# A change to a kernel

A Trainium2 kernel in Tile. Each change is traced through the code before it is run; then its result is given, and at the end why.

## The inputs

From the reference program:

~~~python
D_MODEL = 1024
BATCH = 1
SEQ = 256
DEPTH = 2
CHUNK = 64
Q_BLOCK = 128
ROPE_THETA = 500000.0
HEAD_DIM = 64
MLA_HEADS = 8
DIFF_HEADS = 4
FOX_HEADS = 4
D_MIX = (MLA_HEADS + DIFF_HEADS + FOX_HEADS) * HEAD_DIM
MLA_Q_RANK = 384
MLA_KV_RANK = 256
MLA_NOPE = 64
MLA_ROPE = 32
MLA_V = HEAD_DIM
DIFF_QK = HEAD_DIM // 2
DIFF_V = HEAD_DIM
DIFF_ROT = DIFF_QK // 4
DIFF_W = DIFF_HEADS * HEAD_DIM
FOX_W = FOX_HEADS * HEAD_DIM
IN_SPLITS = (MLA_Q_RANK, MLA_KV_RANK, MLA_ROPE,
             DIFF_W, DIFF_W, DIFF_W,
             FOX_W, FOX_W, FOX_W, FOX_HEADS)
IN_COLS = MLA_Q_RANK + MLA_KV_RANK + MLA_ROPE + 3 * DIFF_W + 3 * FOX_W + FOX_HEADS
N_EXPERTS = 16
N_GROUPS = 4
GROUP_SIZE = N_EXPERTS // N_GROUPS
TOP_K = 2
D_EXPERT = 512
DEEPNORM_ALPHA = (2 * DEPTH) ** 0.25
DEEPNORM_BETA = (8 * DEPTH) ** -0.25
LN_EPS = 1e-5
RMS_EPS = 1e-6
NEG_INF = -1e30
F32 = jnp.float32
DEPTH_2 = 1
QBLK = 128
EPS = 1e-6
REC_HEADS = 4
REC_DK = 128
REC_DV = 128
ATT_HEADS = 8
def setup_inputs(seed=0):
    out = dict(first_inputs(seed))
    for name, value in second_inputs(seed + 1).items():
        if name != "x":
            out[name + "_2"] = value
    return out
def setup_inputs(seed=0):
    import zlib
    import numpy as np
    out = dict(_drawn_inputs(seed))
    spreads = {}
    factors = {'mla_q_norm_g': 8.0,
     'mla_kv_norm_g': 3.451,
     'diff_lam_k1': 3.684,
     'diff_subln_g': 2.792,
     'norm1_g_2': 3.137,
     'norm2_g_2': 5.682,
     'lb_logits_2': 6.311,
     'rec_out_g_2': 8.0,
     'q_norm_g_2': 8.0,
     'k_norm_g_2': 8.0,
     'idx_k_norm_g_2': 3.944,
     'idx_k_norm_b_2': 5.08,
     'attn_out_g_2': 8.0,
     'b_rg_2': 6.687,
     'b_re_2': 8.0}
    for name, (base, spread) in spreads.items():
        noise = np.random.default_rng([zlib.crc32(name.encode()), seed]).standard_normal(out[name].shape)
        drawn = base * np.exp(spread * noise) if base else spread * noise
        out[name] = jnp.asarray(drawn.astype(out[name].dtype))
    for name, factor in factors.items():
        out[name] = (out[name] * factor).astype(out[name].dtype)
    return out
~~~

## The kernel

This version passes the check below. Parts that the changes do not touch are left out, as marked.

~~~python
import math
from contextlib import ExitStack
import numpy as np
import concourse.bass as bass
import concourse.tile as tile
from concourse import mybir
from concourse._compat import with_exitstack
F32 = mybir.dt.float32
F32R = mybir.dt.float32r
BF = mybir.dt.bfloat16
I32 = mybir.dt.int32
U8 = mybir.dt.uint8
# ... lines 13 to 17 left out
D = 1024
P = 128
# ... lines 20 to 30 left out
LATE = (3, 21), (3, 20)
# ... lines 32 to 34 left out
MOE_SEQ = ("wwwqwwwwwwrryxrbwwwwbbwwwwwwwwwrrrbwwwwbbwwwwwwwwwrrrbwwwwbbwwwwwwwwwrrrbwwwwbbwwwwwwwwwwwwwwwwr",
# ... lines 36 to 38 left out
ADA_MX, ADA_TR = ((0, 1, 2, 3), (4, 6, 7, 8, 9), (11,)), (5, 10)
LEVELS = (1, 2, 4, 8, 16, 32, 64)
HALVES = (slice(0, P), slice(P, 3 * P))
class Net:
# ... lines 43 to 45 left out
    def __init__(self, ctx, tc, A, out, dbg=None, stop=None):
# ... lines 47 to 49 left out
        self.cp = en(tc.tile_pool(name="cp", bufs=1))
        self.wp = en(tc.tile_pool(name="wp", bufs=self.NW))
        self.rp = en(tc.tile_pool(name="rp", bufs=self.NR))
        self.bp = en(tc.tile_pool(name="bp", bufs=self.NB))
        self.mp = en(tc.tile_pool(name="mp", bufs=2))
        self.sp = en(tc.tile_pool(name="sp", bufs=2))
        self.pp = en(tc.tile_pool(name="pp", bufs=2, space=bass.MemoryType.PSUM))
        self.dp = en(tc.tile_pool(name="dp", bufs=1, space=bass.MemoryType.DRAM))
# ... lines 58 to 60 left out
    def ps(self, name, tag):
        return self.pp.tile([P, 512], F32, name=name, tag=tag)
    def big(self, shape, name, dt=F32):
        return self.bp.tile(shape, dt, name=name, tag="b")
    def m4(self, shape, name, dt=F32):
        return self.mp.tile(shape, dt, name=name, tag="m4", bufs=3)
    def m2(self, shape, name, dt=F32):
        return self.mp.tile(shape, dt, name=name, tag="m2", bufs=5)
    def m1(self, shape, name, dt=F32):
        return self.mp.tile(shape, dt, name=name, tag="m1", bufs=6)
# ... lines 71 to 94 left out
    def evac(self, out, in_, scale=None, bias=None, eng=None):
        nc = self.nc
        if eng is None:
            eng = "av"[self.flip % 2]
            self.flip += 1
        if eng == "a":
            if bias is not None:
                nc.scalar.activation(out, in_, AF.Identity, bias=bias, scale=1.0 if scale is None else scale)
            else:
                nc.scalar.activation(out, in_, AF.Copy, scale=1.0 if scale is None else scale)
        else:
            if scale is None and bias is None:
                nc.vector.tensor_copy(out, in_)
            elif bias is None:
                nc.vector.tensor_scalar(out, in_, scale, None, op0=ALU.mult)
            else:
                nc.vector.tensor_scalar(out, in_, scale, bias, op0=ALU.mult, op1=ALU.add)
    def loads(self):
# ... lines 113 to 151 left out
    def consts2(self):
        nc, A, cp, c = self.nc, self.A, self.cp, self.c
        ident = c["ident"]
# ... lines 155 to 158 left out
        for n, src in (("identb", ident), ("fmask", msk[:, 0:P]), ("cmask", msk[:, P:2 * P]), ("tri", msk[:, 2 * P:])):
# ... lines 160 to 179 left out
    def rope_tables(self):
        nc, c = self.nc, self.c
        rot = self.r4("rot")
        for j, n in enumerate(("m", "d")):
# ... lines 184 to 193 left out
    def rope_again(self):
# ... lines 195 to 197 left out
        for j, n in enumerate(("Cm", "Sm", "Cd", "Sd")):
            c[n] = rot[:, j]
    def lambdas(self):
        nc, c, cp, sp = self.nc, self.c, self.cp, self.sp
# ... lines 202 to 214 left out
    def ln_scale(self, st, eng):
        nc, sp = self.nc, self.sp
        mv = sp.tile([P, 2], F32, name="mv")
        nc.vector.bn_aggr(mv, st)
        rs = sp.tile([P, 1], F32, name="rs")
        nm = sp.tile([P, 1], F32, name="nm")
# ... lines 221 to 230 left out
    def ln_apply(self, srcs, sc, xn_i, eng="av"):
        rs, nm = sc
        for j in range(2):
            self.evac(xn_i[:, :, j * 64:(j + 1) * 64], srcs[j].rearrange("t (q k) -> t k q", k=8), rs, nm, eng[j])
    def to_T(self, xn, hT, g, b, i, tag="t"):
        nc = self.nc
        for k4 in range(2):
            pt = self.ps("pt", tag)
            for k in range(4):
                nc.tensor.transpose(pt[:, k * P:(k + 1) * P], xn[:, 4 * k4 + k, :], self.c["ident"])
            for k in range(4):
                kk = 4 * k4 + k
                self.evac(hT[:, kk, i * P:(i + 1) * P], pt[:, k * P:(k + 1) * P], g[:, kk:kk + 1], b[:, kk:kk + 1],
                          "av"[k4])
    def ln_in(self):
        c = self.c
        xn = self.big([P, 2, 8, P], "xn")
        hT = self.big([P, 8, S], "hT")
# ... lines 249 to 257 left out
        for i in range(2):
            self.to_T(xn[:, i], hT, c["ln_in_g"], c["ln_in_b"], i, "ts"[i])
        for i in range(2):
            self.hl_tile(hT, hp, i)
        self.rope_angle(0, self.nc.vector)
        self.rope_reduce()
        return hT, hp
# ... lines 265 to 270 left out
    def proj(self, ps, w, hT, c0, m, nk=8):
        for k in range(nk):
            self.nc.tensor.matmul(ps, w[:, k, c0:c0 + m], hT[:, k, :], start=(k == 0), stop=(k == nk - 1))
    def hl_tile(self, x, parts, i):
        nc = self.nc
        hi, lo = parts
        t = slice(i * P, (i + 1) * P)
        for j in range(2):
            k = slice(4 * j, 4 * j + 4)
            nc.scalar.activation(hi[:, k, t], x[:, k, t], AF.Copy)
# ... lines 281 to 285 left out
    def wahead(self, upto, eng=None):
        nc = self.nc
        while self.wi < min(upto, len(self.wq)):
# ... lines 289 to 291 left out
            nc.scalar.activation(wr[:, 0], src, AF.Copy)
# ... lines 293 to 304 left out
    def proj3(self, n, parts, outs, eng=None, tok=False):
        xs = parts
# ... lines 307 to 320 left out
    def tok3(self, n, parts, outs, eng=None):
        yield from self.proj3(n, parts, [(ps, i * P, P, first) for ps, i, first in outs], eng, True)
    def spill(self, hT, i, scale, name, eng=None, tag="t"):
        t = self.m4([P, D], "xs")
        self.to_tok(hT, t, i, scale, eng, tag)
# ... lines 326 to 328 left out
    def unspill(self, ds, name):
        x = self.big([P, 2, D], name)
        for i, d in enumerate(ds):
            self.nc.sync.dma_start(x[:, i, :], d)
        return x
    def rope(self, src, tab, npart, half, scale):
        nc = self.nc
        C, Sg = self.c["C" + tab], self.c["S" + tab]
        if half == 16:
            mask = [(i + 16) % 32 for i in range(32)]
        else:
            mask = [i + 4 if i < 4 else (i - 4 if i < 8 else i) for i in range(32)]
        raw = self.m1([P, S], "rraw")
        nc.scalar.activation(raw[:npart], src, AF.Copy, scale=scale)
        xs = self.m1([P, S], "rxs")
        nc.vector.stream_shuffle(xs[:npart], raw[:npart], mask)
# ... lines 345 to 347 left out
    def scores(self, ps, q, k, mask):
        nc = self.nc
        nc.tensor.matmul(ps[:, 0:P], q[:, 0:P], k[:, 0:P], start=True, stop=False, skip_group_check=True)
        nc.tensor.matmul(ps[:, P:3 * P], q[:, P:S], k, start=False, stop=mask is None, skip_group_check=True)
        if mask is not None and mask.shape[1] == P:
            nc.tensor.matmul(ps.rearrange("p (a b) -> p a b", a=2)[:, :, 0:P], self.c["identb"],
                             mask[:, None, :].to_broadcast([P, 2, P]), start=False, stop=True, skip_group_check=True)
        elif mask is not None:
            nc.tensor.matmul(ps[:, 0:384], self.c["identb"], mask, start=False, stop=True, skip_group_check=True)
    def softmax(self, sc, E):
        nc, sp = self.nc, self.sp
        nm = sp.tile([P, 2], F32, name="nm2", bufs=4)
        sm = sp.tile([P, 2], F32, name="sm2", bufs=4)
        for i, s in enumerate(HALVES):
            nc.vector.reduce_max(nm[:, i:i + 1], sc[:, s], axis=AX.X, negate=True)
            nc.scalar.activation(E[:, s], sc[:, s], AF.Exp, bias=nm[:, i:i + 1], accum_out=sm[:, i:i + 1])
        r = sp.tile([P, 2], F32, name="r2", bufs=4)
# ... lines 365 to 369 left out
    def transp(self, E):
        nc = self.nc
        t = self.ps("ptp", "t")
        for j in range(3):
            nc.tensor.transpose(t[:, j * P:(j + 1) * P], E[:, j * P:(j + 1) * P], self.c["ident"])
        PT = self.m2([P, 384], "PT")
        self.evac(PT, t[:, :384])
        return PT
    def pv(self, po, heads):
        for j in range(2):
            for e, (PT, *v) in enumerate(heads):
# ... lines 381 to 398 left out
    def units(self, nheads, q, k, mask, v, finish, soft=None, norm=None):
        st = {}
        def mk(g):
            def fS():
                ps = self.ps("s", "s")
                self.scores(ps, q(g), k(g), mask)
# ... lines 405 to 432 left out
    def to_tok(self, hT, x, i, scale, eng=None, tag="t"):
        v = x.rearrange("t (q k) -> t k q", k=8)
        for k4 in range(2):
            pt = self.ps("pxt", tag)
            for k in range(4):
                self.nc.tensor.transpose(pt[:, k * P:(k + 1) * P], hT[:, 4 * k4 + k, i * P:(i + 1) * P],
                                         self.c["ident"])
            self.evac(v[:, 4 * k4:4 * k4 + 4, :], pt.rearrange("t (k q) -> t k q", k=4), scale, eng=eng)
# ... lines 441 to 444 left out
    def mixer_loads(self, l):
        pw = self.A["p_w_in"][l]
        W = {}
# ... lines 448 to 456 left out
        for n, src, shape in order:
            W[n] = self.wload(src, shape, "w_" + n)
        W["ada"] = self.ada_loads(ADA_MX[l][:ADA_1[l]])
        W["wo"] = self.out_loads(self.A["p_w_out"][l], OUT[0][0], OUT[0][1])
        return W
# ... lines 462 to 469 left out
    def mixer(self, l, hT, parts, W, ada, mid, tr, load):
# ... lines 471 to 485 left out
        for j in range(2):
            self.proj(pc[j][:, :S], W["w0"], hT, j * P, P)
# ... lines 488 to 496 left out
        xd = [self.spill(hT, i, ALPHA, f"xd{l}") for i in range(2)]
# ... lines 498 to 501 left out
        for _ in self.proj3("w1", parts, [(pc[j][:, :S], j * P, P, True) for j in range(2)]):
# ... lines 503 to 508 left out
        for _ in self.proj3("w2", parts, [(pk[0:36, :S], 128, 36, True), (pc[:, :S], 0, P, True)]):
# ... lines 510 to 519 left out
        def diff_qk(n, dst, sc):
            pd = self.ps("pd", "a")
            yield from self.proj3(n, parts, [(pd[:, j * S:(j + 1) * S], j * P, P, j == 0) for j in range(2)])
# ... lines 523 to 526 left out
        def tok(n, dst):
            pv = self.ps("ptok", "a")
            yield from self.tok3(n, parts, [(pv[:, i * S:(i + 1) * S], i, i == 0) for i in range(2)])
            self.evac(dst.rearrange("p i f -> p (i f)"), pv)
            yield
        fox = {}
        def fox_cum():
            QKf = fox["QKf"] = self.big([P, 2, 4, S], "QKf")
            pcu = self.ps("pcu", "a")
            for h in range(4):
                nc.tensor.matmul(pcu[32 * h:32 * h + 32, :S], c["ident"][r4, 32 + h:33 + h].to_broadcast([4, 32]), ffs[r4],
# ... lines 538 to 545 left out
        def fox_qk(n, t, sc):
            pd = self.ps("pfq", "a")
            yield from self.proj3(n, parts, [(pd[:, j * S:(j + 1) * S], j * P, P, j == 0) for j in range(2)])
            for j in range(4):
                h = slice(j % 2 * 64, j % 2 * 64 + 64)
                self.evac(fox["QKf"][0:64, t, j, :], pd[h, j // 2 * S:j // 2 * S + S], sc)
# ... lines 552 to 554 left out
        xt = []
        def filler():
# ... lines 557 to 559 left out
            for step in FILL[l]:
# ... lines 561 to 571 left out
                elif step == "a":
                    W["ada"] += self.ada_loads(ADA_MX[l][ADA_1[l]:])
                elif step in "123456789":
                    load(int(step))
                elif step == "x":
                    xt.append(self.unspill(xd, "xres"))
                    W["wo"] += self.out_loads(self.A["p_w_out"][l], OUT[0][0], OUT[0][2])
# ... lines 579 to 581 left out
                else:
# ... lines 583 to 585 left out
                    for n in range(2):
                        self.out_mm(acc[i][n], oT, W["wo"], i, n, cc[i], cc[i] + 1)
# ... lines 588 to 601 left out
        fill = filler()
# ... lines 603 to 606 left out
        for j in range(2):
            pr = self.ps("pr", "o")
            self.proj(pr[:, :S], W["uqr"], cq, j * P, P, 3)
# ... lines 610 to 613 left out
        for hp in range(4):
            pq = self.ps("pq", "s")
            self.proj(pq[:, :S], W["uqn"], cq, hp * P, P, 3)
            for h in range(2):
                self.evac(Qm[0:64, 2 * hp + h, :], pq[h * 64:(h + 1) * 64, :S])
            pk = self.ps("pk", "t")
            self.proj(pk[:, :S], W["ukv"], ckv, hp * P, P, 2)
            for h in range(2):
                self.evac(Km[0:64, 2 * hp + h, :], pk[h * 64:(h + 1) * 64, :S])
            if hp in KMC:
                j = KMC.index(hp)
                nc.scalar.activation(Km[64:96, 4 * j:4 * j + 4, :], kr[0:32, None, :].to_broadcast([32, 4, S]), AF.Copy)
# ... lines 626 to 628 left out
        for i in range(2):
            pv = self.ps("pvm", "o")
            for k in range(2):
                nc.tensor.matmul(pv, ckv[:, k, i * P:(i + 1) * P], W["ukv"][:, k, 512:1024], start=(k == 0),
                                 stop=(k == 1))
            self.evac(vm[:, i].rearrange("p h e -> p (h e)"), pv)
        oT = self.big([P, 8, S], "oT")
        def fin_m(pair, po):
            self.evac(oT[:, pair, :], po[:, :S])
# ... lines 638 to 669 left out
        def fin_f(pair, po):
            self.evac(oT[:, 6 + pair, :], po[:, :S])
# ... lines 672 to 674 left out
        next(fill)
        self.pipe(un, fill, PER, EXT)
        for _ in fill:
            pass
        self.dbg(f"oT{l}", oT)
        xt, wo = xt[0], W["wo"]
# ... lines 681 to 684 left out
        for n in range(2):
            self.add_stats(xt, acc[0][n], 0, n, st)
        self.ln_rest(xt, 0, self.ln_scale(st, "p"), xn)
        st = self.stats()
        for n in range(2):
            a = acc[1][n] if acc[1] else self.ps("pout", "s")
            self.out_mm(a, oT, wo, 1, n, cc[1], 8)
            self.add_stats(xt, a, 1, n, st)
        sc = self.ln_scale(st, "p")
        mid(xn)
        self.ln_rest(xt, 1, sc, xn)
        return xn
    def stats(self):
        return self.sp.tile([P, 2, 6], F32, name="st", bufs=3)
    def add_stats(self, xt, a, i, n, st):
        h = xt[:, i, n * 512:(n + 1) * 512]
        self.nc.vector.tensor_add(h, h, a)
        self.nc.vector.bn_stats(st[:, n, :], h)
    def ln_rest(self, xt, i, sc, xn, eng="av"):
        self.ln_apply([xt[:, i, n * 512:(n + 1) * 512] for n in range(2)], sc, xn[:, i], eng)
    def split(self, xn, parts, i):
        nc = self.nc
        hi, lo = parts
        nc.scalar.activation(hi[:, i], xn[:, i], AF.Copy)
        nc.gpsimd.tensor_tensor(lo[:, i], xn[:, i], hi[:, i].bitcast(F32), op=ALU.subtract)
    def router_mm(self, hT, w, n, pr, i):
        for k in range(8):
            self.nc.tensor.matmul(pr[:, i * n:(i + 1) * n], hT[:, k, i * P:(i + 1) * P], w[:, k, :],
                                  start=(k == 0), stop=(k == 7))
    def router1(self, pr):
        nc, c, sp = self.nc, self.c, self.sp
# ... lines 716 to 728 left out
        mask, _ = self.pick(gs.rearrange("p (i g) -> p i g", i=2), bi, t)
        def gates():
            g = bi
            nc.vector.tensor_tensor(g, sc, mask, op=ALU.mult)
# ... lines 733 to 737 left out
        return mask, gates
# ... lines 739 to 747 left out
    def pick(self, gs, val, t):
        nc, c, sp = self.nc, self.c, self.sp
# ... lines 750 to 759 left out
        mask = sp.tile([P, 2, 16], BF, name="p_mask", bufs=1)
        nc.vector.tensor_tensor(mask.rearrange("p i (g j) -> p i g j", g=4),
                                rk[:, :, None, :].to_broadcast([P, 2, 4, 4]),
                                ing[:, :, :, None].to_broadcast([P, 2, 4, 4]), op=ALU.is_lt)
        return mask, xs
    def moe_loads(self, W, SEQ, late):
        order = [x for pr in range(9) for x in ((pr, 0), (pr, 1), (pr - 1, 2)) if 0 <= x[0] < 8]
        seq = [(pr, n, e, h) for pr, n in order for h in range(2) for e in range(2)]
        jobs = list(range(len(seq)))
        if late:
            jobs.insert(late[1], jobs.pop(late[0]))
        w, srcs = {}, {}
        def load(upto):
            if isinstance(upto, tuple):
                upto = 4 * order.index(upto) + 4
            for j in jobs[len(w):max(upto, len(w))]:
                pr, n, e, h = seq[j]
                src = W(2 * pr + e)[n]
                if n < 2:
                    src, m, name = src.rearrange("(p k) f -> p k f", k=8)[:, 4 * h:4 * h + 4, :], 4, "we"
                else:
                    src, m, name = src.rearrange("(c p) f -> p c f", p=P)[:, 2 * h:2 * h + 2, :], 2, "wd"
                t, k = [], 0
                for pool in PARTS.get(SEQ[j], SEQ[j]):
                    d = k + m // {"w": 1, "b": 1, "r": 2, "4": 2, "2": 4}[pool]
                    srcs[j] = src[:, k:d, :]
                    t.append(self.wload(srcs[j], [d - k, src.shape[2]], name, pool))
                    k = d
                w[seq[j]] = [x[:, k, :] for x in t for k in range(x.shape[1])]
                srcs[j] = t[-1], srcs[j]
        def lend():
            js = [j for j in range(16) if SEQ[j] == "w"][-2:]
            return [x for j in js for x in w[seq[j]]], [srcs[j] for j in js]
        def use(pr, n):
            return [w[pr, n, e, 0] + w[pr, n, e, 1] for e in range(2)]
        return load, use, lend
    def moe(self, blk, loads, parts, g, b, mask, gates_fn, W, yacc, colscale, last, fill=iter(())):
        nc, c, sp = self.nc, self.c, self.sp
        hi, lo = parts
        pp = self.ps("ppos", "o")
        nc.tensor.matmul(pp[:, 0:16], c["tri"], mask[:, 0, :], start=True, stop=True)
        nc.tensor.matmul(pp[:, 16:32], c["onesb"], mask[:, 0, :], start=True, stop=False)
        nc.tensor.matmul(pp[:, 16:32], c["tri"], mask[:, 1, :], start=False, stop=True)
        po1 = sp.tile([P, 2, 16], F32, name="m_po", bufs=1)
        nc.vector.tensor_tensor(po1, pp[:, :32].rearrange("p (i e) -> p i e", i=2), mask, op=ALU.mult)
        Gq, xT = {}, {}
        def onehot(q):
            G = Gq[q] = self.m2([P, 2, 4, 64], "G", F32R)
            for i in range(2):
                nc.vector.tensor_tensor(
                    G[:, i], c["it1"][:, None, 0:64].to_broadcast([P, 4, 64]),
                    po1[:, i, 4 * q:4 * q + 4][:, :, None].to_broadcast([P, 4, 64]), op=ALU.is_equal)
        def gather(q):
            x = xT[q] = self.big([P, 8, 256], "xT")
            for k in range(8):
                pg = self.ps("pg", "st"[k % 2])
                n = 0
                for i in range(2):
                    for part in (hi, lo):
                        nc.tensor.matmul(pg[:, :256], part[:, i, k, :], Gq[q][:, i].rearrange("p e s -> p (e s)"),
                                         start=(n == 0), stop=(n == 3))
                        n += 1
                self.evac(x[:, k, :], pg[:, :256], g[:, k:k + 1], b[:, k:k + 1], "av"[k % 2])
        onehot(0)
        pc = self.ps("pcnt", "o")
        nc.tensor.matmul(pc[0:1, 0:16], c["onesb"][:, 0:1], mask[:, 0, :], start=True, stop=False)
        nc.tensor.matmul(pc[0:1, 0:16], c["onesb"][:, 0:1], mask[:, 1, :], start=False, stop=True)
        cnt = sp.tile([1, 1], F32, name="m_cnt", bufs=1)
        nc.vector.reduce_max(cnt, pc[0:1, 0:16], axis=AX.X)
        flag = sp.tile([1, 1], I32, name="m_flag", bufs=1)
        nc.vector.tensor_scalar(flag, cnt, 64.5, None, op0=ALU.is_gt)
        gather(0)
        for _ in fill:
            pass
        gates = gates_fn()
        nc.scalar.preload_act_table_set("silu_and_others")
        gov = sp.tile([P, 2, 16], F32, name="m_gov", bufs=1)
        nc.gpsimd.tensor_scalar(gov, po1, 64.5, None, op0=ALU.is_gt)
        nc.gpsimd.tensor_tensor(gov, gov, gates, op=ALU.mult)
        gt17 = sp.tile([P, 2, 17], F32, name="m_g17", bufs=1)
        nc.vector.tensor_copy(gt17[:, :, 0:16], gates)
        nc.vector.tensor_copy(gt17[:, :, 16:17], c["tid"][:, :, None])
        load, use, lend = loads
        load(MOE_FIRST[blk])
        self.overflow(parts, g, b, W, flag, gov, yacc, colscale, *lend())
        load((0, 2))
        st = [{} for _ in range(8)]
        def expand(pr, n):
            x, o = xT[pr // 2], (pr % 2) * 128
            pz = self.ps("pz", "a")
            w = use(pr, n)
            for k in range(8):
                for e in range(2):
                    nc.tensor.matmul(pz[64 * e:64 * e + 64, :], x[:, k, o + 64 * e:o + 64 * e + 64], w[e][k],
                                     start=(k == 0), stop=(k == 7), skip_group_check=True)
            if n == 0:
                sil = st[pr]["sil"] = self.m2([P, 512], "sil")
                nc.scalar.activation(sil, pz, AF.Silu)
                if pr == 7 and colscale is None:
                    nc.scalar.preload_act_table_set(TABLES)
            else:
                a = st[pr]["a"] = self.m2([P, 512], "act")
                nc.vector.tensor_mul(a, st[pr].pop("sil"), pz)
        def slots(pr):
            G = Gq[pr // 2]
            p17 = self.ps("p17", "o")
            for i in range(2):
                nc.tensor.matmul(p17[:, 0:17], G[:, i, 2 * (pr % 2):2 * (pr % 2) + 2, :].bitcast(F32), gt17[:, i, :],
                                 start=(i == 0), stop=(i == 1))
            s17 = sp.tile([P, 17], F32, name="m_s17", bufs=2)
            nc.vector.tensor_copy(s17, p17[:, 0:17])
            GT = st[pr]["GT"] = self.m1([P, S], "GT", F32R)
            nc.vector.tensor_scalar(GT, c["it1"], s17[:, 16:17], None, op0=ALU.is_equal)
            ge = st[pr]["ge"] = sp.tile([P, 1], F32, name="m_ge", bufs=3)
            for e in range(2):
                nc.gpsimd.tensor_scalar(ge[64 * e:64 * e + 64], s17[64 * e:64 * e + 64, 2 * pr + e:2 * pr + e + 1],
                                        1.0, None, op0=ALU.mult)
        def turn(pr):
            a = st[pr].pop("a")
            pa = self.ps("pa", "t")
            for f in range(4):
                nc.tensor.transpose(pa[:, f * P:(f + 1) * P], a[:, f * P:(f + 1) * P], c["ident"])
            aT = st[pr]["aT"] = self.m2([P, 4, P], "aT")
            nc.scalar.activation(aT.rearrange("p f t -> p (f t)"), pa, AF.Copy)
        def shrink(pr):
            aT, ge, w = st[pr].pop("aT"), st[pr].pop("ge"), use(pr, 2)
# ... lines 886 to 888 left out
            py = [self.ps("py", "o") for n in range(2)]
# ... lines 890 to 892 left out
            for n, f in order:
                for e in range(2):
                    nc.tensor.matmul(py[n][64 * e:64 * e + 64, :], aT[:, f, 64 * e:64 * e + 64],
                                     w[e][f][:, n * 512:(n + 1) * 512], start=(f == 0), stop=(f == 3),
                                     skip_group_check=True)
            for n in range(2):
                s = slice(n * 512, (n + 1) * 512)
                if colscale is None:
                    nc.scalar.activation(yh[:, s], py[n], AF.Copy, scale=ge)
                    nc.vector.scalar_tensor_tensor(yl[:, s], py[n], ge, yh[:, s].bitcast(F32), op0=ALU.mult,
                                                   op1=ALU.subtract)
                else:
                    yf = self.m2([P, 512], "yf")
                    nc.vector.scalar_tensor_tensor(yf, py[n], ge, colscale[:, s], op0=ALU.mult, op1=ALU.mult)
                    nc.scalar.activation(yh[:, s], yf, AF.Copy)
                    nc.vector.tensor_tensor(yl[:, s], yf, yh[:, s].bitcast(F32), op=ALU.subtract)
        def scatter(pr):
            GT = st[pr].pop("GT")
            ys = st[pr].pop("y")
            order = [(i, n) for n in range(2) for i in range(2)]
            if pr == 7:
                order.sort()
            for (i, n), tag in zip(order, "aass"):
                s = slice(n * 512, (n + 1) * 512)
                pt = self.ps("psc", tag)
                for j, y in enumerate(ys):
                    nc.tensor.matmul(pt, GT[:, i * P:(i + 1) * P], y[:, s], start=(j == 0), stop=(j == 1),
                                     skip_group_check=True)
                nc.vector.tensor_tensor(yacc[:, i, s], yacc[:, i, s], pt, op=ALU.add)
                if pr == 7:
                    last(i, n)
        for pr in range(8):
            expand(pr, 0)
            expand(pr, 1)
            if pr > 0:
                shrink(pr - 1)
            slots(pr)
            turn(pr)
            if pr in GATHER:
                gather(GATHER.index(pr) + 1)
            if pr > 0:
                scatter(pr - 1)
            if pr % 2 == 0 and pr < 6:
                onehot(pr // 2 + 1)
            load((min(pr + 1, 7), 2))
            self.ada_step()
        shrink(7)
        scatter(7)
    def overflow(self, parts, g, b, W, flag, gov, yacc, colscale, places, again):
        nc, c = self.nc, self.c
        v = nc.values_load(flag[0:1, 0:1], min_val=0, max_val=1)
# ... lines 944 to 992 stand in the diff
    def prep2(self):
        nc, c, cp, sp = self.nc, self.c, self.cp, self.sp
        t = self.scratch("prep")
        e = t([8])
        nc.scalar.activation(e, c["ccol"], AF.Exp, scale=-1.0)
        nc.gpsimd.tensor_scalar(e, e, 1.0, None, op0=ALU.add)
        nc.vector.reciprocal(e, e)
        cz = c["cz"] = cp.tile([P, 8], F32, name="cz")
        nc.gpsimd.tensor_tensor(cz, c["ccol"], e, op=ALU.mult)
        m = t([4])
        nc.vector.tensor_tensor(m, c["lbl"][:, 0, :], c["lbl"][:, 1, :], op=ALU.max)
        ex = t([2, 4])
        nc.gpsimd.tensor_tensor(ex, c["lbl"], m[:, None, :].to_broadcast([P, 2, 4]), op=ALU.subtract)
        nc.scalar.activation(ex, ex, AF.Exp)
        nc.gpsimd.tensor_tensor(m, ex[:, 0, :], ex[:, 1, :], op=ALU.add)
        nc.vector.reciprocal(m, m)
        lb = c["lb"] = cp.tile([P, 4], F32, name="lb")
        om = c["lb1"] = cp.tile([P, 4], F32, name="lb1")
        nc.gpsimd.tensor_tensor(lb, ex[:, 0, :], m, op=ALU.mult)
        nc.gpsimd.tensor_scalar(om, lb, -1.0, 1.0, op0=ALU.mult, op1=ALU.add)
        nc.gpsimd.tensor_scalar(c["aqg"], c["aqg"], 0.125, None, op0=ALU.mult)
        self.mcol = cp.tile([P, 6, 8], F32, name="mcol")
        self.t5i = self.m2([32, 384], "t5")
        nc.scalar.dma_start(self.t5i, self.A["k_t5"])
    def tables2(self):
        nc, c, cp = self.nc, self.c, self.cp
        pb = self.ps("pb", "o")
        nc.tensor.matmul(pb[0:8, 0:384], c["relb"][0:32, :], self.t5i, start=True, stop=True)
        sb = self.m2([8, 384], "t5b")
        nc.vector.tensor_copy(sb, pb[0:8, 0:384])
# ... lines 1023 to 1034 left out
    def ada(self, blocks, W, tag="t", late=False):
        nc, c = self.nc, self.c
        def rows(j):
            pa = self.ps("pada", tag)
            for k4 in range(2):
                w = W[2 * j + k4]
                for k in range(4):
                    nc.tensor.matmul(pa[32 * k:32 * k + 32, :], c["cz"][:, 4 * k4 + k:4 * k4 + k + 1].to_broadcast([P, 32]), w[:, k, :],
                                     start=(k4 == 0), stop=(k4 == 1), tile_position=(0, 32 * k), skip_group_check=True)
            return pa
        def keep(b, part):
# ... lines 1046 to 1049 left out
            nc.scalar.dma_start(self.adad[seg][:, n * 512:(n + 1) * 512], part[::32, :])
            if whole:
                self.adaq += [lambda: None, lambda: self.column(seg)]
        for j, b in enumerate(blocks):
            self.ada_step()
            pa = rows(j)
            if late:
                yield
            part = self.m2([P, 512], "part")
            nc.scalar.activation(part, pa, AF.Copy)
            keep(b, part)
# ... lines 1061 to 1067 left out
    def total(self, seg):
        nc, c = self.nc, self.c
        r = self.adac[seg]
        o = self.mcol[:, seg, :]
# ... lines 1072 to 1078 left out
    def row_out(self, seg):
        d = self.dp.tile([P, 8], F32, name=f"mrow{seg}")
        self.nc.scalar.dma_start(d, self.mcol[:, seg, :])
        return d
    def row_in(self, d, name):
        g = self.m4([P, D], name)
        self.nc.scalar.dma_start(g, bass.AP(tensor=d.tensor, offset=d.offset, ap=[[0, P], [1, D]]))
        return g
    def mixer2_loads(self):
        pw = self.A["p_w_in_2"]
        W = {}
        o = 0
        for n, w in WIN2_TILES:
            if n == ADA_AT:
                W["ada"] = self.ada_loads(ADA_MX[2])
            W[n] = self.wload(pw[:, o:o + 8 * w].rearrange("p (k f) -> p k f", k=8), [8, w], "w2_" + n)
            o += 8 * w
        W["wo"] = self.out_loads(self.A["p_w_out_2"], OUT[1][0], OUT[1][1])
        return W
    def square2(self, hT, sq, i):
        t = slice(i * P, (i + 1) * P)
        for j in range(2):
            self.nc.scalar.activation(sq[:, 4 * j:4 * j + 4, t], hT[:, 4 * j:4 * j + 4, t], AF.Square)
    def rms2(self, hT, sq, parts, fill):
        nc, c = self.nc, self.c
        hi, lo = parts
# ... lines 1105 to 1113 left out
        for _ in fill:
            pass
        def low(k):
            nc.vector.scalar_tensor_tensor(lo[:, k, :], xa[:, k, :], self.mcol[:, 0, k:k + 1], hi[:, k, :].bitcast(F32),
                                           op0=ALU.add, op1=ALU.subtract)
        for k in range(8):
            nc.vector.scalar_tensor_tensor(xa[:, k, :], hT[:, k, :], self.mcol[:, 1, k:k + 1], r, op0=ALU.mult, op1=ALU.mult)
            nc.scalar.activation(hi[:, k, :], xa[:, k, :], AF.Identity, bias=self.mcol[:, 0, k:k + 1])
# ... lines 1122 to 1124 left out
    def mixer2(self, xT, hT, W, load):
        nc, c, sp = self.nc, self.c, self.sp
# ... lines 1127 to 1131 left out
        def proj2(n, ps):
            for _ in self.proj3(n, hT, [(ps[:, j * S:(j + 1) * S], j * P, P, j == 0) for j in range(2)]):
# ... lines 1134 to 1137 left out
        def iq_p(j):
            ps = self.ps("piq", "a")
            proj2(f"iq{j}", ps)
            self.evac(flat(iq, j), ps)
        def ik_p():
            ps = self.ps("pik", "a")
            for _ in self.proj3("ik", hT, [(ps[0:72, :S], 0, 72, True)]):
                pass
            ik = ikt[:, 0]
            for h in range(2):
                self.evac(ik[64 * h:64 * h + 64], ps[0:64, :S], eng="av"[h])
            iwT = self.m1([P, S], "iwT")
            nc.vector.tensor_scalar(iwT[64:72], ps[64:72, :S], 8 ** -0.5, 0.125, op0=ALU.mult, op1=ALU.mult)
            iw = sp.tile([P, 16], F32, name="iw", bufs=1)
            def steps():
                pw = self.ps("piw", "o")
                for i in range(2):
                    nc.tensor.transpose(pw[:, i * 8:(i + 1) * 8], iwT[64:72, i * P:(i + 1) * P],
                                        c["ident"][64:72, 64:72])
# ... lines 1157 to 1182 left out
        def six():
            for h in range(8):
# ... lines 1185 to 1189 left out
                for i, s in enumerate(HALVES):
# ... lines 1191 to 1200 left out
        def topk():
            for rd in range(8):
                for i, s in enumerate(HALVES):
                    m8 = sp.tile([P, 8], F32, name=f"m8{i}")
# ... lines 1205 to 1212 left out
        def mod():
            yield from self.ada(ADA_MX[2], W["ada"])
# ... lines 1215 to 1260 left out
        for j, e in enumerate(lfs):
# ... lines 1262 to 1266 left out
        nc.scalar.dma_start(TT, bass.AP(tensor=self.t5.tensor, offset=self.t5.offset + 127,
# ... lines 1268 to 1287 left out
        def proj_tok(n, dst, eng=None):
            pv = [self.ps("ptk", "a") for i in range(2)]
            for j in range(2):
                for _ in self.tok3(f"{n}{j}", hT, [(pv[i][:, j * 256:(j + 1) * 256], i, j == 0) for i in range(2)], eng):
# ... lines 1292 to 1294 left out
            for i in range(2):
                self.evac(dst[:, i, :], pv[i], eng="a")
# ... lines 1297 to 1312 left out
        fill = fill_qk()
        for j in range(2):
# ... lines 1315 to 1318 left out
            nc.vector.tensor_tensor(atd[:, j], ps.rearrange("p (h t) -> p h t", h=4),
                                    c["ident"][:, None, :].to_broadcast([P, 4, P]), op=ALU.mult)
# ... lines 1321 to 1346 left out
        def lev_p(lv):
# ... lines 1348 to 1358 left out
            mask = c["lmask"][:, lv, :].rearrange("p (n two c) -> p n two c", two=2, c=cc)[:, None, :, 1, :]
            nc.vector.copy_predicated(out, mask.to_broadcast([P, 8, n, cc]),
# ... lines 1361 to 1363 left out
        for lv in range(6):
            lev_m(lv)
            lev_d(lv + 1)
            next(fill, None)
            lev_e(lv + 1)
            lev_p(lv)
        for _ in fill:
# ... lines 1371 to 1390 left out
        def cross_p():
# ... lines 1392 to 1395 left out
            nc.scalar.activation(atx, ps.rearrange("p (h t) -> p h t", h=4), AF.Copy)
# ... lines 1397 to 1427 left out
        def omm(a, i, n, c0, c1):
            for cc in range(c0, c1):
                src = sg if cc < 4 else attT
                nc.tensor.matmul(a, src[:, cc % 4, i * P:(i + 1) * P], W["wo"][cc][:, n * 512:(n + 1) * 512],
                                 start=(cc == 0), stop=(cc == 7), skip_group_check=True)
        def fill_r():
# ... lines 1434 to 1457 left out
            gb[2] = self.row_in(gd[1], "g2b")
# ... lines 1459 to 1465 left out
        fill = fill_r()
        self.pipe(un, fill, PER2, EXT2)
        for _ in fill:
            pass
        load(8)
        xt = self.unspill(xd, "xtok")
        W["wo"] += self.out_loads(self.A["p_w_out_2"], OUT[1][0], OUT[1][2])
        g1b, g2b = gb[1], gb[2]
# ... lines 1474 to 1479 left out
        def res(i, accs, xn):
            ss = sp.tile([P, 2], F32, name="ss")
            for n in range(2):
# ... lines 1483 to 1485 left out
                nc.vector.tensor_add(xt[:, i, s], xt[:, i, s], t)
                nc.scalar.activation(t, xt[:, i, s], AF.Square, accum_out=ss[:, n:n + 1])
# ... lines 1488 to 1490 left out
            rs = sp.tile([P, 1], F32, name="rs")
# ... lines 1492 to 1495 left out
        def norm(i, xn):
            rs = rss[i]
            for n in range(2):
                self.evac(xn[:, i, :, n * 64:(n + 1) * 64],
                          xt[:, i, n * 512:(n + 1) * 512].rearrange("t (q k) -> t k q", k=8), rs, None, "av"[n])
        c["w20"], c["b20"] = r20[:, :160].rearrange("p (k e) -> p k e", k=8), r20[:, 160:]
        xn = self.big([P, 2, 8, P], "xn3")
        a2, b2 = self.mcol[:, 4, :], self.mcol[:, 3, :]
        pr = self.ps("prt", "o")
        res(0, acc[0], xn)
        h3T = self.big([P, 8, S], "h3T")
        res(1, acc[1], None)
        self.to_T(xn[:, 0], h3T, a2, b2, 0)
        self.router_mm(h3T, c["w20"], 20, pr, 0)
        norm(1, xn)
        parts = self.parts()
        self.split(xn, parts, 0)
        self.to_T(xn[:, 1], h3T, a2, b2, 1)
        self.router_mm(h3T, c["w20"], 20, pr, 1)
        self.split(xn, parts, 1)
        return xt, parts, h3T, pr, g2b
    def router2(self, pr):
        nc, c, sp = self.nc, self.c, self.sp
# ... lines 1519 to 1523 left out
        mask, xs = self.pick(gl, el, t)
        def gates():
# ... lines 1526 to 1537 left out
            nc.vector.tensor_tensor(e2, e2, mask, op=ALU.mult)
# ... lines 1539 to 1544 left out
        return mask, gates
    def hparts(self):
        return self.big([P, 8, S], "hhi", F32R), self.big([P, 8, S], "hlo", F32R)
    def parts(self):
        return self.big([P, 2, 8, P], "xhi", F32R), self.big([P, 2, 8, P], "xlo", F32R)
    def run(self):
        A, nc = self.A, self.nc
        self.loads()
        c = self.c
        W = self.mixer_loads(0)
        nc.scalar.preload_act_table_set("silu_and_others")
        hT, hp = self.ln_in()
        for l in range(2):
            nc.gpsimd.tensor_scalar(c["qg", l], c["qg", l], 96 ** -0.5, None, op0=ALU.mult)
        self.wstream([(n, W[n]) for n in WSTREAM])
        self.wahead(2)
        tr = iter(())
        for l in range(2):
            fill = self.ada(ADA_MX[l], W["ada"])
            h1 = []
            g, b = c["ln1_g", l], c["ln1_b", l]
            pr = []
            def mid(xn):
                h1.append(self.big([P, 8, S], "h1T"))
                self.to_T(xn[:, 0], h1[0], g, b, 0)
                pr.append(self.ps("prt", "o"))
                self.router_mm(h1[0], c["rw"], 16, pr[0], 0)
            We = lambda e: (A["exp_w_gate"][l, e], A["exp_w_up"][l, e], A["exp_w_down"][l, e])
            loads = self.moe_loads(We, MOE_SEQ[0], LATE[0])
            xn = self.mixer(l, hT, hp, W, fill, mid, tr, loads[0])
            h1T, pr = h1[0], pr[0]
            parts = self.parts()
            next(fill, None)
            self.to_T(xn[:, 1], h1T, g, b, 1)
            self.split(xn, parts, 0)
            yacc = self.big([P, 2, D], "yacc")
            self.to_tok(h1T, yacc[:, 0, :], 0, ALPHA, "a", "s")
            self.router_mm(h1T, c["rw"], 16, pr, 1)
            self.dbg(f"h1T{l}", h1T)
            mask, gates = self.router1(pr)
            self.split(xn, parts, 1)
            self.to_tok(h1T, yacc[:, 1, :], 1, ALPHA, "a", "s")
            next(fill, None)
            xn2, sts = [], []
            def last(i, n):
                if i == 0 and n == 0:
                    xn2.append(self.big([P, 2, 8, P], "xn2"))
                if n == 0:
                    sts.append(self.stats())
                nc.vector.bn_stats(sts[i][:, n, :], yacc[:, i, n * 512:(n + 1) * 512])
                if n == 1:
                    self.ln_rest(yacc, i, self.ln_scale(sts[i], LNE), xn2[0], "aa" if i == 0 else "av")
            self.moe(0, loads, parts, g, b, mask, gates, We, yacc, None, last, fill)
            Wa = self.ada_loads(ADA_TR[l:l + 1])
            W = self.mixer_loads(1) if l == 0 else self.mixer2_loads()
            fill = self.ada(ADA_TR[l:l + 1], Wa, "s", l == 0)
            hT = self.big([P, 8, S], "h2T")
            next(fill)
            if l == 0:
                hp = self.hparts()
                self.wstream([(n, W[n]) for n in WSTREAM])
                for i in range(2):
                    self.to_T(xn2[0][:, i], hT, c["ln2_g", l], c["ln2_b", l], i, "ta"[i])
                next(fill)
                for i in range(2):
                    self.hl_tile(hT, hp, i)
                tr = fill
                self.wahead(2)
            else:
                sq = self.big([P, 8, S], "sq2")
                self.wstream([(n, W[n]) for n, _ in WIN2_TILES])
                for i in range(2):
                    self.to_T(xn2[0][:, i], hT, c["ln2_g", l], c["ln2_b", l], i, "ta"[i])
                    self.square2(hT, sq, i)
                hp = self.hparts()
                self.wahead(2)
                self.rms2(hT, sq, hp, fill)
        We = lambda e: (A["w1_2"][0, e], A["w3_2"][0, e], A["w2_2"][0, e])
        loads = self.moe_loads(We, MOE_SEQ[1], LATE[1])
        xt, parts, h3T, pr, g2b = self.mixer2(hT, hp, W, loads[0])
        self.dbg("x1", xt)
        self.dbg("h3T", h3T)
        mask, gates = self.router2(pr)
        def last(i, n):
            s = slice(n * 512, (n + 1) * 512)
            nc.sync.dma_start(self.out[0, i * P:(i + 1) * P, s], xt[:, i, s])
        self.moe(1, loads, parts, self.mcol[:, 4, :], self.mcol[:, 3, :], mask, gates, We, xt, g2b, last)
@with_exitstack
def kernel_body(ctx, tc, A, out, dbg=None, stop=None):
    Net(ctx, tc, A, out, dbg, stop).run()
WIN_TILES = (("w0", 256), ("w1", 256), ("w2", 164), ("dq", 256), ("dk", 256), ("dv", 256), ("fq", 256), ("fk", 256),
             ("fv", 256))
WSTREAM = ("w1", "w2", "dq", "dk", "dv", "fq", "fk", "fv")
WIN2_TILES = (("iq0", 256), ("ik", 72), ("iq1", 256), ("rq0", 256), ("rq1", 256), ("rf0", 256), ("rf1", 256),
              ("rg0", 256), ("rg1", 256), ("ak0", 256), ("ak1", 256), ("aq0", 256), ("aq1", 256), ("av0", 256),
              ("av1", 256), ("ri0", 256), ("ri1", 256))
PACK0 = (("ident", 128), ("ln_in_g", 8), ("ln_in_b", 8), ("freq", 4))
PACK1 = tuple((f"{k}{l}", n) for l in range(2) for k, n in
              (("ln1_g", 8), ("ln1_b", 8), ("ln2_g", 8), ("ln2_b", 8), ("qg", 3), ("kvg", 2), ("sg", 1), ("fb", 1))) + (
    ("rw", 128), ("rb", 16), ("ccol", 8), ("n1g", 8), ("n2g", 8), ("lbl", 8), ("rog", 4), ("aog", 4), ("aqg", 1),
    ("akg", 1), ("ikg", 1), ("ikb", 1), ("relb", 8), ("bada", 48), ("it1", 256), ("tid", 2),
    ("aug", 4), ("tri4", 16))
PACK2 = (("w20", 160), ("b20", 20))
def host_consts():
    f32 = np.float32
    p = np.arange(P)
    c = {"ident": np.eye(P, dtype=f32)}
    fm = (500000.0 ** (-np.arange(0, 32, 2) / 32)).astype(f32)
    fd = (500000.0 ** (-np.arange(0, 8, 2) / 8)).astype(f32)
    fr = np.zeros((P, 4), f32)
    fr[:, 0] = fm[p % 16]
    fr[:, 1] = np.where(p % 32 < 16, -1.0, 1.0)
    rot = p % 32 < 8
    fr[:, 2] = np.where(rot, fd[p % 4], 0.0)
    fr[:, 3] = np.where(rot, np.where(p % 32 < 4, -1.0, 1.0), 0.0)
    c["freq"] = fr
    masks = np.concatenate([np.where(p[None, :] > p[:, None], -1e30, 0.0),
                            np.where(p[None, :] // 64 > p[:, None] // 64, -1e30, 0.0), p[:, None] <= p[None, :]], 1)
    c["it1"] = np.broadcast_to(np.arange(1, S + 1, dtype=f32), (P, S))
    c["tid"] = np.stack([p + 1, p + 129], 1).astype(f32)
# ... lines 1665 to 1673 left out
    for i, cc in enumerate(LEVELS):
# ... lines 1675 to 1681 left out
def host_layout(inp):
# ... lines 1683 to 1736 left out
    parts = []
    for n, w in WIN2_TILES:
        if n == "ik":
            parts.append(w2[:, 4096:4168])
        else:
            a = o[n[:2]] + 256 * int(n[2])
            parts.append(w2[:, a:a + 256])
    out["p_w_in_2"] = tiles(np.concatenate(parts, 1), [n for _, n in WIN2_TILES])
# ... lines 1745 to 1747 left out
def kernel(**inputs):
# ... lines 1749 to 1752 left out
    for name, a in host_layout({n: np.asarray(v) for n, v in inputs.items()}).items():
        arrays[f"in_{name}"] = a
        A[name] = nc.dram_tensor(f"in_{name}", a.shape, mybir.dt.from_np(a.dtype), kind="ExternalInput").ap()
# ... lines 1756 to 1760 left out
~~~

## The check

Each version is built for the chip and then run in the instruction-level simulator with its race detector on. The run must end, and the outputs must be finite and agree with the reference within bounds. A version can fail by a data race, a semaphore race, a deadlock, NaN or inf, wrong values, a read of memory that it has not written, or a refusal by the build. The simulator fills memory that was never written with NaN and refuses most reads of bytes that still belong to an earlier tile. Tile gives a tile its slot at its first write; tiles of one tag take their slots in the order in which the code first writes them, while other ready work may be reordered; a deadlock over slots is found when the kernel is built.

## Change 1, to the kernel above

~~~diff
--- before.py
+++ after.py
@@ -944,49 +944,49 @@
         with self.tc.If(v > 0):
             govd = self.dp.tile([P, 32], F32, name="govd")
             nc.gpsimd.dma_start(govd, gov.rearrange("p i e -> p (i e)"))
+            hT = [x.rearrange("p (k t) -> p k t", k=4) for x in places[:4]]
             for i in range(2):
-                hT = [x.rearrange("p (k t) -> p k t", k=4) for x in places[:2]]
                 for k in range(8):
                     pt = self.ps("opt", "t")
                     for n, part in enumerate(parts):
                         nc.tensor.matmul(pt[:, :P], part[:, i, k, :].bitcast(F32), c["ident"],
                                          start=(n == 0), stop=(n == 1))
-                    self.evac(hT[k // 4][:, k % 4, :], pt[:, :P], g[:, k:k + 1], b[:, k:k + 1])
-                with self.tc.For_i(0, 16) as e:
-                    w3 = W(bass.ds(e, 1))
-                    gc = places[7][:, 0:1]
-                    nc.gpsimd.dma_start(gc, govd[:, bass.ds(e + 16 * i, 1)])
+                    self.evac(hT[2 * i + k // 4][:, k % 4, :], pt[:, :P], g[:, k:k + 1], b[:, k:k + 1])
+            gc = self.sp.tile([P, 2, 1], F32, name="m_gc", bufs=1)
+            with self.tc.For_i(0, 16) as e:
+                w3 = W(bass.ds(e, 1))
+                nc.gpsimd.dma_start(gc, govd.rearrange("p (i e) -> p i e", i=2)[:, :, bass.ds(e, 1)])
+                for i in range(2):
                     pz = []
                     for n in range(2):
                         z = self.ps("oz", "a")
                         src = w3[n].rearrange("o (p k) f -> p (o k) f", k=8)
                         for k in range(8):
-                            w = places[2 + k % 2]
+                            w = places[4 + k % 2]
                             nc.gpsimd.dma_start(w, src[:, k, :])
-                            nc.tensor.matmul(z, hT[k // 4][:, k % 4, :], w, start=(k == 0), stop=(k == 7))
+                            nc.tensor.matmul(z, hT[2 * i + k // 4][:, k % 4, :], w, start=(k == 0), stop=(k == 7))
                         pz.append(z)
-                    a = places[4]
+                    a = places[6]
                     nc.scalar.activation(a, pz[0], AF.Silu)
                     nc.vector.tensor_mul(a, a, pz[1])
                     pa = self.ps("opa", "t")
                     for f in range(4):
                         nc.tensor.transpose(pa[:, f * P:(f + 1) * P], a[:, f * P:(f + 1) * P], c["ident"])
-                    aT = places[5].rearrange("p (f t) -> p f t", f=4)
-                    nc.scalar.activation(aT.rearrange("p f t -> p (f t)"), pa, AF.Copy)
+                    nc.scalar.activation(a, pa, AF.Copy)
                     src = w3[2].rearrange("o (c p) f -> p (o c) f", p=P)
                     for n in range(2):
                         py = self.ps("opy", "o")
                         s = slice(n * 512, (n + 1) * 512)
                         for f in range(4):
-                            w = places[2 + f % 2]
+                            w = places[4 + f % 2]
                             nc.gpsimd.dma_start(w, src[:, f, s])
-                            nc.tensor.matmul(py, aT[:, f, :], w, start=(f == 0), stop=(f == 3))
+                            nc.tensor.matmul(py, a[:, f * P:(f + 1) * P], w, start=(f == 0), stop=(f == 3))
                         if colscale is None:
-                            nc.vector.scalar_tensor_tensor(yacc[:, i, s], py, gc, yacc[:, i, s], op0=ALU.mult,
+                            nc.vector.scalar_tensor_tensor(yacc[:, i, s], py, gc[:, i], yacc[:, i, s], op0=ALU.mult,
                                                            op1=ALU.add)
                         else:
-                            t = places[6]
-                            nc.vector.scalar_tensor_tensor(t, py, gc, colscale[:, s], op0=ALU.mult, op1=ALU.mult)
+                            t = places[7]
+                            nc.vector.scalar_tensor_tensor(t, py, gc[:, i], colscale[:, s], op0=ALU.mult, op1=ALU.mult)
                             nc.vector.tensor_add(yacc[:, i, s], yacc[:, i, s], t)
             for t, src in again:
                 nc.gpsimd.dma_start(t, src)
~~~

### Trace

1. Hunks, in order.
 - `hT` moves out of the `i` loop and covers `places[:4]`, not `places[:2]`.
 - The `evac` destination index becomes `2 * i + k // 4`.
 - `gc` leaves `places[7][:, 0:1]` and becomes an `sp` tile [P, 2, 1], tag `m_gc`, bufs 1.
 - `For_i(0, 16)` now stands outside the Python loop over `i`: one loop with two unrolled bodies. One DMA per trip fetches both gate columns.
 - `w` moves from places 2/3 to 4/5, `a` from 4 to 6, `t` from 6 to 7. `aT` (place 5) goes; its copy lands in `a`.
 - The scalar operand becomes `gc[:, i]`.
 - PSUM tags per trip: `a` 4 tiles, `t` 2, `o` 4, each tag with 2 bufs.

2. What are the eight places? `lend` takes the last two "w" jobs below 16 and concatenates `w[seq[j]]`. The old code indexed `places[7]` and split places 0 and 1 as k=4, t=128 for a 128-column evacuation. A gate/up job gives four slices `x[:, k, :]` of 512 columns, a down job two of 1024. Reaching index 7 from two jobs requires four slices from each. So places 0-3 are one tile and 4-7 the other, each slice [P, 512]. Splitting places 2 and 3 as `(k t)` with k=4 is valid, 4 × 128 = 512.

3. Filling `hT`. i=0, k=0 writes `hT[0][:, 0, :]`; k=3 writes `hT[0][:, 3, :]`; k=4 writes `hT[1][:, 0, :]`; k=7 writes `hT[1][:, 3, :]`. i=1, k=0 writes `hT[2][:, 0, :]`; k=7 writes `hT[3][:, 3, :]`. All 16 blocks are written before the loop. The reader `hT[2 * i + k // 4][:, k % 4, :]` uses the same index for all 16, so no block is read unwritten. `evac` is called 16 times as before, so the alternation in `self.flip` keeps its parity.

4. Does anything in the loop overwrite places 0-3? Loop writes are `places[4 + k % 2]`, `places[4 + f % 2]`, `places[6]` and `places[7]`. None is below 4, so the activations survive all 16 trips. This is needed now, as both halves are read on every trip.

5. Is `a` live twice? On trip 0, i=0: Silu writes place 6, `tensor_mul` reads it and `pz[1]`, then four transposes put its blocks into `pa`. `nc.scalar.activation(a, pa, AF.Copy)` reads the full 512 columns of `pa`, so it depends on all four transposes, and they are the last readers of the old `a`. The overwrite cannot precede a transpose that it needs. Column block f of `pa` is the transpose of block f, so `a[:, f * P:(f + 1) * P]` equals the old `aT[:, f, :]`. For i=1 the Silu overwrites place 6; Tile tracks the write after the i=0 down matmuls. The values agree.

6. Buffers `w`. For k=0, 2, 4, 6 place 4 is filled and used, for odd k place 5. Each DMA write after a matmul read is a tracked dependency on the same tile. Down stage f=0..3 alternates the same way, twice per i. Could the DMA touch `a`? Place 6 starts 1024 columns into that tile, places 4 and 5 end there; the byte ranges are disjoint. With `colscale`, `t` uses place 7, which no longer contains `gc`, so the full 512-column write of `t` clobbers no gate. Had `gc` stayed in place 7 it would have been lost.

7. The gate DMA. `govd` is [P, 32], written from `gov.rearrange("p i e -> p (i e)")`, so column 16·i + e holds gate (i, e). The view `p (i e) -> p i e` with i=2 gives strides 32, 16, 1 and `ds(e, 1)` selects [P, 2, 1]. On trip 0 these are columns 0 and 16; trip 7, columns 7 and 23; trip 15, columns 15 and 31. The last is inside 32. The old address `e + 16 * i` names the same elements. Both sides are F32 with shape [P, 2, 1], so there is no cast. Is the step of 16 a refusal? The Trainium skill treats scattered elements as extra descriptors, a cost, and names no refusal there. Here that is 256 four-byte elements over 128 partitions, far under the limits. Partition is dim 0 of the SBUF side.

8. `gc[:, i]` is [P, 1] at 4·i bytes into its tile, fp32 aligned, the legal form of a per-partition scalar for the vector engine. One DMA fills both columns before either is read; the reading instruction depends on that DMA's completion. The next trip's DMA overwrites `gc` only past the back edge, whose drain and all-engine barriers separate it from vector reads of the previous trip.

9. Slot of `m_gc`. Its name is not among the printed `sp` names, and its first write is the DMA inside the loop. It has one buffer, one tile per call of `overflow`, and three calls that follow each other, so no call holds two. Nothing else can hold that slot while its readers wait. The growth is 8 bytes per partition before padding; the full SBUF total cannot be formed because pool sizes are left out.

10. PSUM slots in a trip. i=0 takes two `a` banks for `pz`; both end at `tensor_mul`. i=1 takes them again after that release. `pa` takes one of two `t` banks, then i=1 the other. Each `py` takes an `o` bank and ends at its vector read. The i=1 tiles need only i=0 consumers, which need nothing from i=1. No cycle forms. Each accumulating group has its own bank with start at k=0 or f=0, so flags of one group do not clear another's.

11. Sums into `yacc`. Row half i receives experts 0 to 15 in order, as before; the halves occupy different `yacc[:, i, s]` ranges. The changed loop order leaves each element's addition order intact.

12. Restoration. `for t, src in again` still reloads both lent tiles after the loop, covering places 0-3 and 4-7 in full, places 2, 3 and 7 included. The reloads are tracked after the last matmul and vector reads, so later `use` calls see weights.

13. No fault was found. The riskiest new access is the overwrite of `a` by its own transpose; the full read of `pa` in `nc.scalar.activation(a, pa, AF.Copy)` closes it. The remaining risk is a builder objection to the small strided DMA or the extra `sp` slot, which no printed line supports. The forecast is that the version passes.

Verdict before the run: it passes the check (chance of passing: 89 in 100).

### Result

The version passed the check.

## Why change 1 passed

A near version deadlocked:

~~~text
DeadlockException: Deadlock detected!
Tile we_1871 (needed by I-1872, InstDMACopy from kernel.py::93) is waiting for a slot of tag 'b' of pool 'bp' (bufs=7); all of that tag's slots are held by h1T_1619, we_1859, we_1869, xT_1771, xhi_1649, xlo_1650, yacc_1684.
If the tiles on a line above must be live at the same time, raise bufs= for their tag or give some of them another tag.
  line 1750, in kernel: with tile.TileContext(nc) as tc:
~~~

From that version to this one (the hunks that bear on the fault; 5 others are left out):

~~~diff
--- before.py
+++ after.py
@@ -842,5 +842,5 @@
         load, use, lend = loads
         load(MOE_FIRST[blk])
-        self.overflow(hT, W, flag, gov, yacc, colscale, *lend())
+        self.overflow(parts, g, b, W, flag, gov, yacc, colscale, *lend())
         load((0, 2))
         st = [{} for _ in range(8)]
@@ -945,7 +945,15 @@
             govd = self.dp.tile([P, 32], F32, name="govd")
             nc.gpsimd.dma_start(govd, gov.rearrange("p i e -> p (i e)"))
+            hT = [x.rearrange("p (k t) -> p k t", k=4) for x in places[:4]]
+            for i in range(2):
+                for k in range(8):
+                    pt = self.ps("opt", "t")
+                    for n, part in enumerate(parts):
+                        nc.tensor.matmul(pt[:, :P], part[:, i, k, :].bitcast(F32), c["ident"],
+                                         start=(n == 0), stop=(n == 1))
+                    self.evac(hT[2 * i + k // 4][:, k % 4, :], pt[:, :P], g[:, k:k + 1], b[:, k:k + 1])
+            gc = self.sp.tile([P, 2, 1], F32, name="m_gc", bufs=1)
             with self.tc.For_i(0, 16) as e:
                 w3 = W(bass.ds(e, 1))
-                gc = places[3].rearrange("p (i f) -> p i f", i=2)[:, :, 0:1]
                 nc.gpsimd.dma_start(gc, govd.rearrange("p (i e) -> p i e", i=2)[:, :, bass.ds(e, 1)])
                 for i in range(2):
@@ -955,9 +963,9 @@
                         src = w3[n].rearrange("o (p k) f -> p (o k) f", k=8)
                         for k in range(8):
-                            w = places[k % 3]
+                            w = places[4 + k % 2]
                             nc.gpsimd.dma_start(w, src[:, k, :])
-                            nc.tensor.matmul(z, hT[:, k, i * P:(i + 1) * P], w, start=(k == 0), stop=(k == 7))
+                            nc.tensor.matmul(z, hT[2 * i + k // 4][:, k % 4, :], w, start=(k == 0), stop=(k == 7))
                         pz.append(z)
-                    a = places[4]
+                    a = places[6]
                     nc.scalar.activation(a, pz[0], AF.Silu)
                     nc.vector.tensor_mul(a, a, pz[1])
@@ -1588,5 +1595,5 @@
                 if n == 1:
                     self.ln_rest(yacc, i, self.ln_scale(sts[i], LNE), xn2[0], "aa" if i == 0 else "av")
-            self.moe(0, loads, parts, h1T, g, b, mask, gates, We, yacc, None, last, fill)
+            self.moe(0, loads, parts, g, b, mask, gates, We, yacc, None, last, fill)
             Wa = self.ada_loads(ADA_TR[l:l + 1])
             W = self.mixer_loads(1) if l == 0 else self.mixer2_loads()
~~~

The easiest place to break was the lifetime of the source activations. Overflow now serves both token halves inside one expert loop, so it needs all 16 transposed blocks. The line that keeps it right is `hT = [x.rearrange("p (k t) -> p k t", k=4) for x in places[:4]]`: the blocks are rebuilt from `parts` into a lent weight tile. `gather` reads `hi` and `lo` on later pairs anyway, so this adds no long-lived tile of tag `b`.

The near version passed `h1T` into `moe` and read `hT[:, k, i * P:(i + 1) * P]` in overflow. Its message lists `h1T_1619` among the seven holders of tag `b`, with `xhi_1649`, `xlo_1650`, `yacc_1684`, `xT_1771` and two `we` tiles, while `we_1871` waits. The code writes `load(MOE_FIRST[blk])` before `self.overflow`, so `we_1871` likely belongs to that load, and `h1T` could be freed only after the later overflow. The message supplies the rule: a tile needs a free slot of its tag. Without the argument, the printed last reads of `h1T` (`to_tok`, `router_mm`, the debug call) precede `moe`. The deadlock was found while building, so nothing reached a chip.

The trace in hindsight. The forecast was right. Steps 2 to 4 decided it: two lent tiles give eight 512-column places, 16 blocks fill places 0 to 3, and loop writes to places start at 4. Steps 5 to 8 close the reuse of `a` and the gate columns.

Step 10 is false in "both end at `tensor_mul`": `pz[0]` is last read by the Silu activation; only `pz[1]` ends at `tensor_mul`. Its no-cycle finding stands.

The trace never asked which tag-`b` tiles overflow keeps alive, the risk the near version shows.

The pass settles the builder doubts of step 13, the strided gate DMA and the extra `sp` slot. It does not show that the `If` body was executed; whether any input overflows is not printed. Step 9 leaves the space total to unprinted pool sizes.

To carry over. When a conditional fallback is changed to read an activation tile directly, check whether that read holds the tile's slot past loads of the same tag written before the fallback. Rebuilding the data in lent space from tiles that stay live anyway avoids the hold.
